# A change to a kernel

A Trainium2 kernel in raw Bass. Each change is traced through the code before it is run; then its result is given, and at the end why.

## The inputs

From the reference program:

~~~python
D_MODEL = 2048
BATCH = 1
SEQ = 256
DEPTH = 1
SSM_WIDTH = D_MODEL // 2
SSM_GROUP = 16
SSM_GROUPS = SSM_WIDTH // SSM_GROUP
SSM_STATE = 64
DT_MIN = 0.001
DT_MAX = 0.1
ATTN_HEADS = 8
HEAD_DIM = 128
ATTN_WIDTH = ATTN_HEADS * HEAD_DIM
MOBA_BLOCK = 256
MOBA_TOPK = 3
Q_BLOCK = 128
REL_BUCKETS = 32
REL_MAX_DIST = 128
D_FF = 4 * D_MODEL
N_MOD = 6
EPS = 1e-6
NEG_INF = -1e30
IN_WIDTH = SSM_WIDTH + 3 * ATTN_WIDTH + 2 * D_MODEL
D_RNN = 2048
N_RNN_BLOCKS = 8
RNN_BLOCK = D_RNN // N_RNN_BLOCKS
CONV_WIDTH = 4
LRU_C = 8.0
N_Q_HEADS = 32
N_KV_HEADS = 4
HEAD_DIM_2 = 64
Q_GROUP = N_Q_HEADS // N_KV_HEADS
WINDOW = 128
ATTN_BLOCK = 128
ROPE_THETA = 10000.0
D_FF_2 = 4 * D_MODEL
RMS_EPS = 1e-6
NEG_INF_2 = -1e30
IN_SPLITS = (D_RNN, D_RNN, N_Q_HEADS * HEAD_DIM_2, N_KV_HEADS * HEAD_DIM_2, N_KV_HEADS * HEAD_DIM_2, D_MODEL, D_MODEL)
IN_OFFSETS = tuple(int(o) for o in np.cumsum(IN_SPLITS)[:-1])
D_IN = int(sum(IN_SPLITS))
_drawn_inputs = setup_inputs
def setup_inputs(seed=0):
    out = dict(first_inputs(seed))
    for name, value in second_inputs(seed + 1).items():
        if name != "x":
            out[name + "_2"] = value
    return out
def setup_inputs(seed=0):
    import zlib
    import numpy as np
    out = dict(_drawn_inputs(seed))
    spreads = {}
    factors = {'rel_bias': 2.681,
     'norm_mix_g': 8.0,
     'ssm_a_re': 64.0,
     'ssm_a_im': 64.0,
     'ssm_log_dt': 64.0,
     'ssm_b_re': 64.0,
     'ssm_b_im': 64.0,
     'ssm_c_re': 64.0,
     'ssm_c_im': 64.0,
     'b_glu': 35.349,
     'norm_mlp_g': 5.078,
     'b_rg_a_2': 61.472,
     'b_rg_x_2': 8.0,
     'attn_sinks_2': 4.004,
     'conv_b_2': 3.519}
    for name, (base, spread) in spreads.items():
        noise = np.random.default_rng([zlib.crc32(name.encode()), seed]).standard_normal(out[name].shape)
        drawn = base * np.exp(spread * noise) if base else spread * noise
        out[name] = __import__('jax').numpy.asarray(drawn.astype(out[name].dtype))
    for name, factor in factors.items():
        out[name] = (out[name] * factor).astype(out[name].dtype)
    return out
~~~

## The kernel

This version passes the check below. Parts that the changes do not touch are left out, as marked.

~~~python
from contextlib import ExitStack
import math
import numpy as np
import concourse.bass as bass
from concourse import mybir
from concourse.alu_op_type import AluOpType as ALU
F32 = mybir.dt.float32
F32R = mybir.dt.float32r
I32 = mybir.dt.int32
ACT = mybir.ActivationFunctionType
AX = mybir.AxisListType.X
P = 128
T = 256
# ... lines 14 to 19 left out
NADA = 64
STAGES = 8
# ... lines 22 to 30 stand in the diff
MAGIC = 12582912.0
TWO_PI = 2.0 * math.pi
# ... lines 33 to 45 left out
def constants():
    ident = np.eye(P, dtype=np.float32)
# ... lines 48 to 56 left out
    part = np.zeros((P, 4), np.float32)
# ... lines 58 to 62 left out
    return {"c_ident": ident, "c_hot": hot, "c_neg": neg, "c_part": part, "c_flip": ident[::-1], "c_mask": mask, "c_same": np.tile(np.eye(32, dtype=np.float32), (4, 4)),
# ... lines 64 to 67 left out
    def one(self):
        self.n += 1
        return self.n
class Points:
    def __init__(self, sem, *names):
        self.sem = sem
        self.value = {name: i + 1 for i, name in enumerate(names)}
    def at(self, name):
        return self.sem, self.value[name]
# ... lines 77 to 89 left out
    def __init__(self, name, i, first, units, nk, operand, ready, freed, by_token=False):
        self.name, self.i, self.first, self.units, self.nk = name, i, first, units, nk
# ... lines 92 to 116 left out
def program(nc, ctx, I, out, scr_x, scr_b):
    def sb(name, shape, dt=F32):
        return ctx.enter_context(nc.sbuf_tensor(name, shape, dt))
    def sem(name):
        return ctx.enter_context(nc.semaphore(name))
# ... lines 122 to 125 left out
    with nc.sbuf_tensor("RF", [P, 16384], F32) as RF:
        pass
    R = sb("R", [P, 16384], F32R)
    F = sb("F", [P, 24576])
    ident = sb("ident", [P, P])
    ones = sb("ones", [P, P])
    cols = sb("cols", [P, 480])
    mod = sb("mod", [P, 96])
    der = sb("der", [P, 16, 16])
    part = sb("part", [P, 4])
# ... lines 136 to 138 left out
    aacc = sb("aacc", [P, 1024])
    PS = ctx.enter_context(nc.psum_tensor("PS", [P, 8, 512], F32))
    def fv(off, n):
        return F[:, off:off + n]
    def f3(off, k, n=T):
        return F[:, off:off + k * n].rearrange("p (k n) -> p k n", k=k)
    w2 = lambda n: I[n].rearrange("o a b -> (o a) b")
    rows = lambda n: I[n].rearrange("o (k p) -> (o k) p", p=P)
# ... lines 147 to 158 stand in the diff
    ct = F[:, CT:CT + 2048].rearrange("p (c f s) -> p c f s", c=2, f=8)
    ffr = F[:, FFR:FFR + 2048].rearrange("p (r n) -> p r n", r=2)
    C_C, C_G1, C_BADA = 0, 16, 32
    C_GM, C_GF, C_SD, C_BG = 128, 144, 160, 168
    C_PRE, C_POST, C_MPRE, C_MPOST, C_LAM = 176, 192, 208, 224, 240
    C_CW, C_CB, C_BA, C_BX = 256, 320, 336, 352
# ... lines 165 to 167 left out
    cact, A1, A2, hbg, spc, hba, hbx, eps = (dcol(i) for i in range(8))
    th_c, lam9, lam10, lamz, lamz2, lamq, eps2, gfp = dcol(8), dcol(9), dcol(10), dcol(11), dcol(12), dcol(13), dcol(14, 1), dcol(15)
# ... lines 170 to 173 left out
    mag, ec, es, fr, fi = (pv(i) for i in range(5))
    dt_, th_, a_, b_, c_, d_, g_ = (pv(i) for i in range(5, 12))
    ec2, es2, ar, ai, mag2, fr2, fi2 = dt_, th_, a_, b_, c_, d_, g_
# ... lines 177 to 181 left out
    ALONE = 6
    sv_of = lambda m: sv_[m % 2 if m < ALONE else m % 4]
# ... lines 184 to 190 stand in the diff
    ct2 = [x.rearrange("p (f s) -> p f s", f=8) for x in ct2_]
    xh_ = [RF[:, 10240:11264], RF[:, 11264:12288], *ct2_]
# ... lines 193 to 202 left out
    ss2, r1 = fv(8960, 256), fv(8704, 256)
# ... lines 204 to 221 left out
    acc_done, row_done, acc_folded = sem("acc_done"), sem("row_done"), sem("acc_folded")
    c_in, small_in, x_in, hot_in, bc_in, bias_in, rope_in = (sem(n) for n in (
        "c_in", "small_in", "x_in", "hot_in", "bc_in", "bias_in", "rope_in"))
    x2_in = [sem(f"x2_in{p}") for p in range(4)]
    x_saved, bias_saved, out_saved = sem("x_saved"), sem("bias_saved"), sem("out_saved")
# ... lines 227 to 235 stand in the diff
    c_masked, b_made, m_turned, m_copied = sem("c_masked"), sem("b_made"), sem("m_turned"), sem("m_copied")
    row_copied, row_turned, modrow, acc_turned, modacc = (sem(n) for n in (
        "row_copied", "row_turned", "modrow", "acc_turned", "modacc"))
    n1_scaled, n1_hi, h_ready = sem("n1_scaled"), sem("n1_hi"), sem("h_ready")
# ... lines 240 to 351 left out
    for x in panels:
        if x.two_sums:
            x.bank = 4 * (x.i % 2)
        elif x.name in ("o", "conv") or x.name == "ff2" and x.i < 12:
            x.bank = 2 * (x.i % 4)
        elif x.name in ("KV", "Q"):
            x.bank = 4
        elif x.name == "ff2":
            x.bank = 2 * (x.i % 2)
        else:
            x.bank = 2 * (order[id(x)] % 2)
    def passed(name, i):
# ... lines 364 to 380 stand in the diff
            if x.units < 8 or x.name in ("glu", "ps", "pa"):
                return n, 7
            if 2 <= x.ids.index(n) < 5 and (x.name != "ff1" or x.i > 1):
# ... lines 384 to 386 left out
    resume, closes = 0, []
# ... lines 388 to 402 left out
    TICKS += range(len(TAKEN), NW)
    def prepared(n):
        if n < 0:
            return [at_ada[n + NADA]] + [at_unit[i] for i in EARLY.get(n + NADA, ())]
        if n < len(TAKEN):
            return []
# ... lines 409 to 421 stand in the diff
            (at_unit[97], at_unit[440], pair(RAWN, V, V + 1024), (y_done, 16)))
    def time_of(j):
        return next((t for t in more if t[0] <= j < t[1]), None)
    place_of, latest = [], [-1] * STAGES
    for j in range(len(units)):
# ... lines 427 to 434 left out
    def words(j):
        i = slot(j)
        return raw[:, i, :] if i < RAWN else time_of(j)[2][i]
    def before(j):
        return users[slot(j)][nth[j] - 1] if nth[j] else None
    def consumed(j):
        kind, n = units[j][0], units[j][1]
# ... lines 442 to 446 left out
    def sync_program():
        for j, (kind, n, nk, src) in enumerate(units):
# ... lines 449 to 452 left out
            sp.dma_start(words(j).rearrange("p (k n) -> p k n", k=nk), src).then_inc(raw_in[slot(j)], 16)
# ... lines 454 to 456 left out
                sp.dma_start(out[0, i * P:(i + 1) * P, q * 512:q * 512 + 512], Xt[:, i, q * 512:q * 512 + 512]).then_inc(out_saved, 16)
        sp.wait_ge(out_saved, 128)
# ... lines 459 to 466 stand in the diff
            if free[b] is not None:
                pe.wait_ge(*free[b])
        def condition():
            pe.wait_ge(c_in, 32)
            pe.transpose(PS[:, 6, 0:16], S0[0:16, :], ident[0:16, 0:16]).then_inc(p_once.sem, 1)
        def columns():
            pe.wait_ge(small_in, 16 * 18)
            pe.wait_ge(*v_once.at("ldt"))
            for i, (S, n) in enumerate(((S0, 128), (S1, 128), (S2, 112), (S3, 96))):
                t = pe.transpose(PS[:, 7, i * 128:i * 128 + n], S[0:n, :], ident[0:n, 0:n])
            t.then_inc(p_once.sem, 1)
        def bias():
# ... lines 479 to 485 stand in the diff
            for f2 in range(8):
                bank = 4 + f2 % 3
                if f2 >= 3:
                    pe.wait_ge(x_copied, f2 - 2)
                for i in range(2):
                    for j in range(2):
                        kt = 2 * f2 + j
# ... lines 493 to 497 left out
        def stats(point, src, made, read, bank=4):
            pe.wait_ge(*made)
            pe.wait_ge(*v_once.at("ones"))
            wait_bank(bank)
            pe.matmul(PS[:, bank, 0:T], ones[:, :], src, start=True, stop=True).then_inc(p_once.sem, 1)
            free[bank] = read
        def stats_by_tile(point, ahead, first, read):
            pe.wait_ge(n_sum, ahead)
            pe.wait_ge(*v_once.at("ones"))
# ... lines 507 to 513 left out
        def x_sums():
            pe.wait_ge(*v_once.at("ones"))
            wait_bank(4)
            for p in range(4):
                pe.wait_ge(sq_done, p + 1)
                for m in range(4):
                    t = pe.matmul(PS[:, 4, 0:T], ones[:, :], fv(9216 + m * T, T), start=(p + m == 0), stop=(p == m == 3))
                t.then_inc(sq_used, 1)
                yield
# ... lines 523 to 556 stand in the diff
                t = pe.matmul(PS[:, bank, j:j + 1], a[:, j * P:j * P + P], ones[:, 0:1], start=True, stop=True)
            t.then_inc(acc_turned, 1)
            free[bank] = (modacc, g + 1)
            yield
# ... lines 561 to 567 stand in the diff
            free[bank] = (modacc, g + 1)
            yield
        def b_turn():
            pe.wait_ge(bc_in, 32)
            wait_bank(5)
            wait_bank(6)
            by_p = bnat.rearrange("r (m q) -> r m q", q=16)
            for q in range(16):
# ... lines 576 to 597 stand in the diff
                pe.wait_ge(c_masked, ci + 1)
                for half in range(2):
                    wait_bank(5 + half)
                    for j in range(4):
                        t = pe.transpose(PS[:, 5 + half, j * P:j * P + P], ct[:, ci, 4 * half + j, :], ident[:, :])
                    t.then_inc(m_turned, 1)
# ... lines 604 to 608 left out
            pe.wait_ge(m_copied, 12)
# ... lines 610 to 616 left out
            t.then_inc(m_turned, 1)
# ... lines 618 to 631 left out
        def ssm():
            pe.wait_ge(m_copied, 8)
# ... lines 634 to 687 left out
        def head(hd):
# ... lines 689 to 706 left out
            pe.matmul(PS[:, ba, 128:256], vn[:, 1, vh], pt[:, 256:384], start=False, stop=True,
                      skip_group_check=True).then_inc(av_done, 1)
# ... lines 709 to 727 left out
        def pair(pr):
# ... lines 729 to 734 left out
            hs = [slice(64 * x, 64 * x + 64) for x in range(2)]
# ... lines 736 to 756 left out
            for x in range(2):
                t = pe.matmul(PS[hs[x], ba[0], 128:256], fv(VN + 256 + kv * 64, 64), pt[:, 384 * x + 256:384 * x + 384], start=False, stop=True,
                              skip_group_check=True)
# ... lines 760 to 864 left out
        def side(n):
# ... lines 866 to 870 left out
            if n == -NADA + 25:
                bias()
            if n == X_SUMS:
# ... lines 874 to 890 stand in the diff
                new.append(bias_tiles())
            new += [head(hd) for hd in range(8) if n == HEAD_TICK[hd]]
            new += [turn_merged(*m) for m in merges(n)]
            if n == end_of["w_out", 3]:
                stats_by_tile("stat2", SQ_RES1 + 3, 0, a_once.at("std2"))
# ... lines 896 to 924 left out
    def vector_program():
        v = vec
        def setup():
            for k in range(4):
# ... lines 929 to 934 stand in the diff
            v.wait_ge(*a_once.at("th"))
            v.scalar_tensor_tensor(cact, th_c, 1.0, PS[:, 6, 0:16], ALU.add, ALU.mult).then_inc(v_own, 1)
            v.wait_ge(v_own, vt.one())
            v.tensor_scalar(cact, cact, 0.5, None, ALU.mult).then_inc(v_once.sem, 1)
# ... lines 939 to 942 left out
        def angles():
            v.wait_ge(*a_once.at("dt"))
# ... lines 945 to 947 left out
            v.wait_ge(*a_once.at("sin"))
            one_less_two_squares(ec).then_inc(v_once.sem, 1)
# ... lines 950 to 955 stand in the diff
            v.tensor_scalar(k, x, 1.0 / TWO_PI, MAGIC, ALU.mult, ALU.add).then_inc(v_own, 1)
# ... lines 957 to 967 left out
        def inverse(std):
            v.wait_ge(*a_once.at(std))
            v.reciprocal(rstd[:, :], rstd[:, :]).then_inc(v_once.sem, 1)
        def parameters():
# ... lines 972 to 976 left out
            v.wait_ge(*a_once.at("mag"))
            v.tensor_tensor(a_, mag, ec, ALU.mult).then_inc(v_own, 1)
# ... lines 979 to 981 left out
            v.tensor_tensor(b_, mag, es, ALU.mult).then_inc(v_own, 1)
# ... lines 983 to 1020 left out
            v.tensor_tensor(fi2, fi, ar, ALU.mult).then_inc(v_own, 1)
            v.wait_ge(v_own, vt.one())
            v.tensor_tensor(fi2, mag2, fi2, ALU.add).then_inc(v_own, 1)
            v.wait_ge(v_own, vt.one())
            v.tensor_tensor(mag2, mag, mag, ALU.mult).then_inc(v_once.sem, 1)
# ... lines 1026 to 1029 left out
        def softplus():
            lam = col(C_LAM)
            v.tensor_scalar(lam9, lam, -1.0, None, ALU.mult).then_inc(v_own, 1)
            v.wait_ge(v_own, vt.one())
            v.tensor_tensor(lam10, lam9, lam, ALU.min).then_inc(v_once.sem, 1)
            for i in range(3):
                yield
            v.wait_ge(*a_once.at("lam"))
# ... lines 1038 to 1053 left out
            v.tensor_scalar(lam9, lam9, 0.0, None, ALU.max).then_inc(v_own, 1)
            v.wait_ge(v_own, vt.one())
# ... lines 1056 to 1088 stand in the diff
                for s in range(2):
                    t = v.tensor_scalar(spread[:, ci, :, s, :], csr[:, ci, :].rearrange("p (f n) -> p f n", f=8),
                                        part[:, 1 + s:2 + s], 1.0 if ci == 0 else -1.0, ALU.mult, ALU.mult)
# ... lines 1092 to 1095 left out
            bc = lambda x: x.unsqueeze(2).broadcast_to([P, 32, 32])
# ... lines 1097 to 1100 left out
            v.wait_ge(m_copied, 12)
            v.wait_ge(m_turned, 13)
            v.tensor_tensor(t0, c1, bc(ai), ALU.mult)
            v.tensor_tensor(n0, c0, bc(ar), ALU.mult).then_inc(v_own, 1)
            made = vt.one()
            yield
            v.wait_ge(v_own, made)
            v.tensor_tensor(n0, n0, t0, ALU.add)
            yield
            v.tensor_tensor(t1, c0, bc(ai), ALU.mult)
            v.tensor_tensor(n1, c1, bc(ar), ALU.mult).then_inc(v_own, 1)
            made = vt.one()
            yield
            v.wait_ge(v_own, made)
            v.tensor_tensor(n1, n1, t1, ALU.subtract).then_inc(v_once.sem, 1)
# ... lines 1116 to 1122 stand in the diff
            v.wait_ge(v_own, vt.one())
            v.wait_ge(*v_once.at("rstd1"))
            v.wait_ge(*a_once.at("b"))
            for n in range(10):
                if n > 1:
                    k = 8 * q + n - 2
                    v.wait_ge(n1_hi, k + 1)
                    v.scalar_tensor_tensor(h.lo(k), tile(k), mod[:, k:k + 1], h.hi(k).bitcast(F32),
                                           ALU.add, ALU.subtract).then_inc(h_ready, 1)
                if n < 8:
                    k = 8 * q + n
                    if n > 2:
                        v.wait_ge(h_ready, k - 2)
                    v.scalar_tensor_tensor(tile(k), X3[:, k, :], A1[:, k:k + 1], rstd1, ALU.mult, ALU.mult).then_inc(n1_scaled, 1)
                if n == 9:
                    yield
# ... lines 1139 to 1153 stand in the diff
            v.wait_ge(y_done, 16)
# ... lines 1155 to 1161 stand in the diff
            yield
            yield
            v.wait_ge(acc_turned, g + 1)
            for q in range(4):
                rows_, sums = slice(32 * q, 32 * q + 32), PS[32 * q:32 * q + 32, bank, 0:32].rearrange("p (k b) -> p b k", b=4)
                t = v.tensor_tensor(mod[rows_, o:o + 8], sums[:, q, :], cols[rows_, C_BADA + o:C_BADA + o + 8], ALU.add)
            t.then_inc(modacc, 1)
        def ssm():
            for i in range(16):
# ... lines 1171 to 1188 left out
                v.tensor_tensor(bu[:, :, 1, :], bu[:, :, 1, :], z[:, :, 1, :], ALU.subtract).then_inc(v_own, 1)
# ... lines 1190 to 1219 left out
        def head(hd):
# ... lines 1221 to 1245 left out
            v.tensor_tensor(ya.lo(hd), PS[:, ba, 0:256], ya.hi(hd).bitcast(F32), ALU.subtract).then_inc(ya_ready, 1)
        def glu(p, x):
# ... lines 1248 to 1252 left out
            for half in range(2):
# ... lines 1254 to 1257 left out
                if half or p:
                    v.wait_ge(glu_v, 2 * p + half)
# ... lines 1260 to 1265 left out
            v.scalar_tensor_tensor(ys.lo(4 * p, 4), full, 0.5, ys.hi(4 * p, 4).bitcast(F32), ALU.mult, ALU.subtract).then_inc(ys_ready, 1)
            yield
        def banks(x):
            return PS[:, x.bank:x.bank + 2, :].rearrange("p a n -> p (a n)")
        def both_halves(x):
# ... lines 1271 to 1278 stand in the diff
                if i == 0:
                    v.wait_ge(h_ready, 16)
                    v.wait_ge(x_saved, 16)
                v.wait_ge(*a_once.at("part%d" % (2 + i)))
# ... lines 1283 to 1291 left out
        def gate2(x, off, off1, done, made, op, n0):
# ... lines 1293 to 1295 left out
            v.wait_ge(made, 4)
# ... lines 1297 to 1302 left out
            v.scalar_tensor_tensor(op.lo(4 * x.i, 4), turned_bank(x.i), 0.5, op.hi(4 * x.i, 4).bitcast(F32), ALU.mult, ALU.subtract).then_inc(mg_ready, 1)
# ... lines 1304 to 1383 left out
        def rope_tables():
            two = lambda a: a.rearrange("p (j n) -> p j n", j=2)
# ... lines 1386 to 1540 left out
        def rope(x):
# ... lines 1542 to 1563 left out
        def pair(pr):
# ... lines 1565 to 1587 left out
            two = lambda a: a.rearrange("p (a b) -> p a b", a=2)
# ... lines 1589 to 1679 left out
        def finale():
# ... lines 1681 to 1685 left out
            v.wait_ge(*a_once.at("stdf"))
# ... lines 1687 to 1691 left out
            for q in range(4):
                v.wait_ge(*((f_scaled, q + 1) if q < 3 else (o3_scaled, 1)))
                for i in range(2):
                    c = slice(q * 512, q * 512 + 512)
                    og = Ot[:, i, c] if q < 3 else og3[:, i, :]
# ... lines 1697 to 1716 stand in the diff
                v.scalar_tensor_tensor(a, r, cact[:, kt:kt + 1], a, ALU.mult, ALU.add).then_inc(acc_done, 1)
        def main(n):
            if n == -NADA:
                setup()
            for j in prepared(n):
                kind, i = units[j][0], units[j][1]
                if kind == "acc":
                    partial_sum(i, j)
                elif kind == "w":
                    v.wait_ge(hi_done, i + 1)
                    v.tensor_tensor(wlo[:, i % SPN, :], words(j), whi[:, i % SPN, :].bitcast(F32), ALU.subtract).then_inc(lo_done, 1)
        def side(n):
# ... lines 1729 to 1731 left out
            if n == -NADA + 10:
                angles()
            if n == -NADA + 13:
                new.append(parameters())
# ... lines 1736 to 1750 stand in the diff
                new.append(ssm())
            new += [gelu(ft) for ft in range(8) if n == phase_tick(13 + 8 * ft)]
# ... lines 1753 to 1808 left out
    def scalar_program():
        a = act
        def setup():
            a.dma_start(ident[:, :], I["c_ident"]).then_inc(c_in, 16)
# ... lines 1813 to 1818 stand in the diff
            a.activation(th_c, PS[:, 6, 0:16], ACT.Tanh, scale=0.5).then_inc(a_once.sem, 1)
        def columns():
            a.wait_ge(*p_once.at("cols"))
            for i, n in enumerate((128, 128, 112, 96)):
                t = a.copy(cols[:, i * 128:i * 128 + n], PS[:, 7, i * 128:i * 128 + n])
            t.then_inc(a_once.sem, 1)
            a.wait_ge(*a_once.at("cols"))
            a.activation(dt_, col(C_LD, 32), ACT.Exp).then_inc(a_once.sem, 1)
            a.wait_ge(*v_once.at("mag_arg"))
            a.activation(mag, a_, ACT.Exp).then_inc(a_once.sem, 1)
            a.wait_ge(*v_once.at("angle"))
            a.activation(es, th_, ACT.Sin)
            a.activation(ec, th_, ACT.Sin, scale=0.5).then_inc(a_once.sem, 1)
        def x_copies():
            for f2 in range(8):
                a.wait_ge(x_turned, f2 + 1)
# ... lines 1835 to 1842 stand in the diff
                    a.wait_ge(sq_used, p)
                a.activation(fv(9216, 1024), fv(XT + p * 1024, 1024), ACT.Square).then_inc(sq_done, 1)
                yield
                yield
        def b_copy():
# ... lines 1848 to 1854 stand in the diff
                yield
                yield
        def bias_save():
            a.wait_ge(*v_once.at("bias"))
            a.dma_start(scr_b, negr[0:8, :]).then_inc(bias_saved, 16)
        def x_save():
            a.wait_ge(x_copied, 8)
            a.dma_start(scr_x, fv(XT, 4096)).then_inc(x_saved, 16)
        def deviation(point):
            made = {"std1": (sq_used, 4), "std2": p_once.at("stat2"), "std4": p_once.at("stat4")}[point]
            a.wait_ge(*made)
            a.activation(rstd[:, :], PS[:, 4, 0:T], ACT.Sqrt, scale=1.0 / D, bias=eps[:, 0:1]).then_inc(a_once.sem, 1)
        def lambda_exp():
            yield
            a.wait_ge(*v_once.at("lam"))
# ... lines 1870 to 1893 stand in the diff
                for half in range(2):
                    n += 1
                    a.wait_ge(m_turned, n)
                    a.copy(ct[:, ci, 4 * half:4 * half + 4, :], PS[:, 5 + half, :].rearrange("p (a n) -> p a n", a=4)).then_inc(m_copied, 1)
# ... lines 1898 to 1900 left out
            a.wait_ge(m_turned, 13)
            a.copy(fv(SW, 256), PS[:, 6, 0:256]).then_inc(m_copied, 1)
        def norm1(q):
            for n in range(8):
                k = 8 * q + n
                a.wait_ge(n1_scaled, k + 1)
                a.activation(h.hi(k), norm_tile(k), ACT.Identity, bias=mod[:, k:k + 1]).then_inc(n1_hi, 1)
# ... lines 1908 to 1910 left out
        def copied(x, dst, done):
            a.wait_ge(*passed(x.name, x.i))
            a.copy(dst, banks(x)).then_inc(done, 1)
# ... lines 1914 to 2049 left out
        def convolve(x):
# ... lines 2051 to 2062 left out
            for m in range(4):
                k = 4 * p + m
                t = a.activation(xc3[:, k, :], full[:, m * T:m * T + T], ACT.Identity, scale=cols[:, C_CW + 48 + k:C_CW + 49 + k],
                                 bias=cols[:, C_CB + k:C_CB + k + 1])
# ... lines 2067 to 2186 left out
        def turned_x():
            for j in range(8):
                i, q = j % 2, j // 2
                a.wait_ge(f_turned, j + 1)
                a.copy(Xt[:, i, q * 512:q * 512 + 512], PS[:, 4 + j % 4, :]).then_inc(f_copied, 1)
# ... lines 2192 to 2198 left out
        def finale():
            a.wait_ge(*v_once.at("ms"))
            a.activation(rsf, rsf, ACT.Sqrt, scale=1.0 / D, bias=eps[:, 0:1]).then_inc(a_once.sem, 1)
        def main(n):
            if n == -NADA:
                setup()
            for j in prepared(n):
                if units[j][0] == "w":
# ... lines 2207 to 2210 left out
                    a.activation(whi[:, i % SPN, :], words(j), ACT.Copy).then_inc(hi_done, 1)
        def side(n):
# ... lines 2213 to 2223 left out
            if n == NEARLY + 1:
                x_save()
            if n == SOFTPLUS_TICK:
# ... lines 2227 to 2235 stand in the diff
            if n in NORM1:
                new.append(norm1(NORM1.index(n)))
# ... lines 2238 to 2511 left out
~~~

## The check

Each version is built for the chip and then run in the instruction-level simulator with its race detector on. The run must end, and the outputs must be finite and agree with the reference within bounds. A version can fail by a data race, a semaphore race, a deadlock, NaN or inf, wrong values, a read of memory that it has not written, or a refusal by the build. The simulator fills memory that was never written with NaN and refuses most reads of bytes that still belong to an earlier tile. The race detector takes semaphore waits and drains, with what follows from them, as order. Queue order serves between TensorE's matmuls and transposes, except in the row-tile case below; on another engine it does not order a compute instruction's write after an earlier compute instruction's read, whatever the distance. It also counts as data races, when nothing orders them, two engines on one PSUM bank and 32-partition quadrant, reads included; two matmuls from different row tiles of one tiling mode into one bank and quadrant; and two Pool instructions in which different Q7 cores both read or both write the same 16 partitions, the cores being counted from each operand's start partition. A wait on an engine's compute instruction covers its earlier compute instructions. Most reads of SBUF or PSUM bytes last written under another tensor's name are refused, padding included.

## Change 1, to the kernel above

~~~diff
--- before.py
+++ after.py
@@ -22,9 +22,10 @@
 ADAP = ((20, 0), (78, 16), (84, 21), (101, 29), (185, 96), (207, 96), (300, 128))
 LAG = 2
 HALF = 128
-NEARLY = 19
-TAKEN = {37 + n * 26 // 15: n for n in range(16)}
-EARLY = {a - 3: (n,) for a, n in TAKEN.items()} | {61 + n: (16 + n,) for n in range(3)}
+NTAKEN = 17
+NEARLY = NTAKEN + 3
+TAKEN = {33: 0} | {36 + n * 27 // (NTAKEN - 1): n + 1 for n in range(NTAKEN - 1)}
+EARLY = {31: (0,)} | {a - 3: (n,) for a, n in TAKEN.items() if n} | {61 + n: (NTAKEN + n,) for n in range(3)}
 NWIDE = 56
 NXN = 16
 SSM0 = 24
@@ -147,12 +148,13 @@
     XT, GA, GB, U, E0, STG, BB, SW, XN, LB, CT = 0, 0, 4096, 8192, 10240, 12288, 14336, 14336, 17408, 17408, 19456
     Q, K, V, BH, AW, GLT, XR, FFR = 10240, 12288, 14336, 16384, 18432, 20880, 10240, 0
     XC, Q2, KK, VN, ROT, GW, AWK2, GT, O = 0, 4096, 14336, 15360, 16384, 17408, 20480, 14336, 4096
+    X2 = 21504
     S0, S1, S2, S3 = (fv(STG + 128 * i, 128) for i in range(4))
     ldt = fv(STG + 512, 2)
     relb, hot, negr = fv(STG + 516, 8), fv(STG + 524, 384), fv(STG + 908, 384)
     xn = f3(XN, 2, D)
     csr = f3(BB + 1024, 2, 512)
-    bnat, bsr = fv(XN, 2048), F[:, BB:BB + 1024].rearrange("p (q c t) -> p q c t", q=16, c=2)
+    bnat, bsr = fv(X2, 2048), F[:, BB:BB + 1024].rearrange("p (q c t) -> p q c t", q=16, c=2)
     X3, u3, xr3, xc3, O3 = f3(XT, 16), f3(U, 8), f3(XR, 16), f3(XC, 16), f3(O, 16)
     q3, k3, bh, vn = f3(Q, 8), f3(K, 8), f3(BH, 8), f3(U, 2, 1024)
     lb = F[:, LB:LB + 2048].rearrange("p (c f s) -> p c f s", c=2, f=8)
@@ -184,7 +186,6 @@
     ptmp2 = quad(SW + 2560)
     ptmp16 = fv(16384, 1024).rearrange("p (k n) -> p k n", k=16)
     u_even, u_odd = (u3.rearrange("p f (c e) -> p f e c", e=2)[:, :, e, :] for e in range(2))
-    X2 = 21504
     turned32, folded, same = fv(X2, 1024), fv(X2 + 1024, 32), fv(X2 + 1056, P)
     lb2 = fv(X2, 2048).rearrange("p (c f s) -> p c f s", c=2, f=8)
     ct2_ = [fv(X2 + 2048, 1024), RF[:, 15360:16384]]
@@ -227,9 +228,9 @@
     v_own, a_own, g_own = sem("v_own"), sem("a_own"), sem("g_own")
     vt, at, gt_ = Tally(), Tally(), Tally()
     v_once = Points(sem("v_once"), "ones", "eps", "eps2", "cact", "ldt", "mag_arg", "angle", "turn", "turn2", "f", "f2",
-                    "bias", "gfp", "rstd1", "ct2", "ga0", "ga1", "ga2", "A2", "rstd2", "angle2", "rope", "lam", "spc", "ss2", "rstd3", "r1", "y", "rstd4",
+                    "bias", "row0", "gfp", "rstd1", "ct2", "ga0", "ga1", "ga2", "A2", "rstd2", "angle2", "rope", "lam", "spc", "ss2", "rstd3", "r1", "y", "rstd4",
                     "rs4", "ms", "msr", "rstdf")
-    a_once = Points(sem("a_once"), "th", "cols", "dt", "mag", "sin", "std1", "b", "part0", "part1", "part2", "part3", "part4", "std2", "sin2", "lam", "std3", "std3b",
+    a_once = Points(sem("a_once"), "th", "cols", "dt", "mag", "sin", "b", "std1", "part0", "part1", "part2", "part3", "part4", "std2", "sin2", "lam", "std3", "std3b",
                     "std4", "stdf")
     p_once = Points(sem("p_once"), "c", "cols", "b", "bias", "stat2", "stat3", "stat3b", "stat4", "stat4b")
     x_turned, x_copied, sq_done, sq_used = sem("x_turned"), sem("x_copied"), sem("sq_done"), sem("sq_used")
@@ -364,17 +365,16 @@
         return unit_done, end_of[name, i] + 1
     wada = w2("w_ada")
     units = []
-    acc_groups = [(1, 0), (1, 1), (2, 0), (2, 1), (3, 0), (3, 1), (4, 0), (4, 1), (5, 0), (5, 1)]
+    acc_groups = [(2, 0), (2, 1), (3, 0), (3, 1), (4, 0), (4, 1), (5, 0), (5, 1)]
     def ada_src(g, q, kt):
         return wada[kt * P:(kt + 1) * P, g * D + q * 1024:g * D + q * 1024 + 1024].rearrange("p (k n) -> p k n", k=1)
     def weight_unit(n):
         return "w", n, 4 if panel_of[n].nk == 4 else 2, unit_src[n]
     for a in range(NADA):
-        kt, q = a % 32 // 2, a // 32
-        units.append(("acc", 16 * q + kt, 1, ada_src(1, q, kt)) if a % 2 == 0 else ("row", 16 * q + kt, 1, ada_src(0, q, kt)))
+        units.append(("row", a, 1, ada_src(a % 2, a // 32, a % 32 // 2)))
         units += [weight_unit(n) for n in EARLY.get(a, ())]
     NSTART = len(units)
-    extra = [("acc", 32 + 16 * n + kt, 1, ada_src(g, q, kt)) for n, (g, q) in enumerate(acc_groups[2:]) for kt in range(16)]
+    extra = [("acc", 16 * n + kt, 1, ada_src(g, q, kt)) for n, (g, q) in enumerate(acc_groups) for kt in range(16)]
     def close_at(n):
         while True:
             x = panel_of[n]
@@ -409,13 +409,15 @@
         first = max(NSTART, at_unit[min(n - 1 + LOOK, NW - 1)] + 1)
         return range(first, at_unit[min(n + LOOK, NW - 1)] + 1)
     acc_tick = {units[j][1]: n for n in TICKS for j in prepared(n) if units[j][0] == "acc"}
-    close_tick = [-32, len(TAKEN)] + [n for n, bank in closes]
-    assert all(acc_tick[16 * g + 15] < close_tick[g] for g in range(2, 10))
-    close_bank = [4, 4] + [bank for n, bank in closes]
+    close_tick = [n for n, bank in closes]
+    assert all(acc_tick[16 * g + 15] < close_tick[g] for g in range(8))
+    close_bank = [bank for n, bank in closes]
     row_bank, row_close_bank = (0, 7), (2, 5)
     rstd1 = PS[:, 4, T:2 * T]
     def norm_tile(k):
-        return PS[:, ((2, 3, 5) if k < 8 else (5, 6, 7))[k % 8 % 3], 0:T]
+        if k < 8:
+            return PS[:, 2 + k % 4 // 2, k % 2 * T:k % 2 * T + T]
+        return PS[:, (5, 6, 7)[k % 8 % 3], 0:T]
     pair = lambda i, a, b: {i: fv(a, 1024), i + 1: fv(b, 1024)}
     tables, outputs = pair(RAWN, E0, E0 + 1024), pair(RAWN + 2, CT, CT + 1024)
     more = ((0, NXN, tables, None), (NXN, NWIDE, {**tables, **outputs}, (x_copied, 8)), (NWIDE, NSTART, outputs, (x_copied, 8)),
@@ -459,8 +461,10 @@
         sp.wait_ge(x_saved, 16)
         sp.wait_ge(bias_saved, 16)
     X_TURN, COLUMNS, X_SUMS = -NADA + 6, -NADA + 10, -NADA + 12
-    B_TURN, MATRICES, MATRICES_C = -NADA + 24, -NADA + 40, len(TAKEN) + 4
-    ROW_CLOSE, NORM1 = [-32, len(TAKEN)], [-31, len(TAKEN) + 1]
+    B_TURN, MATRICES_C = -NADA + 11, len(TAKEN) + 2
+    MATRIX = (-NADA + 17, -NADA + 18, -NADA + 19, -NADA + 37)
+    MATRIX_TURN = (-NADA + 23, -NADA + 26, -NADA + 30, -NADA + 40)
+    ROW_CLOSE, NORM1 = [-33, len(TAKEN)], [-32, len(TAKEN) + 1]
     def tensor_program():
         free = {b: (h_ready, 8) if b in (2, 3) else None for b in range(8)}
         def wait_bank(b):
@@ -479,7 +483,7 @@
             pe.wait_ge(hot_in, 64)
             pe.wait_ge(*a_once.at("cols"))
             pe.matmul(PS[0:8, 7, 0:384], relb[0:32, :], hot[0:32, :], start=True, stop=True).then_inc(p_once.sem, 1)
-            free[7] = v_once.at("bias")
+            free[7] = v_once.at("row0")
         def x_turn():
             pe.wait_ge(x_in, 32)
             pe.wait_ge(*v_once.at("cact"))
@@ -523,34 +527,34 @@
                 yield
             free[4] = a_once.at("std1")
         def row_matmuls(n, j):
-            q, kt = n // 16, n % 16
+            q, g, kt = n // 32, n % 2, n % 32 // 2
             pe.wait_ge(*landed(j))
             if n == 0:
                 pe.wait_ge(*v_once.at("cact"))
-            if q and kt == 0:
+            if n == 32:
                 wait_bank(row_bank[1])
             for part in range(4):
                 o = 32 * part
-                t = pe.matmul(PS[o:o + 1, row_bank[q], 0:T], cact[:, kt:kt + 1], words(j)[:, part * T:part * T + T],
-                              start=(kt == 0), stop=(kt == 15))
+                t = pe.matmul(PS[o:o + 1, row_bank[q], g * T:g * T + T], cact[:, kt:kt + 1], words(j)[:, part * T:part * T + T],
+                              start=(n % 32 == 0), stop=(kt == 15), skip_group_check=True)
             t.then_inc(row_done, 1)
         def row_close(q):
             bank = row_close_bank[q]
             pe.wait_ge(row_copied, q + 1)
             if q:
                 wait_bank(bank)
-                wait_bank(bank + 1)
-            for j in range(8):
-                half, c = j % 2, j // 2
-                o = 32 * half
-                t = pe.matmul(PS[:, bank + half, c:c + 1], aacc[o:o + 1, c * P:c * P + P], ones[o:o + 1, 0:1], start=True, stop=True)
+            for g in range(2):
+                for c in range(2):
+                    o = 512 * q + T * g + P * c
+                    t = pe.matmul(PS[:, bank, 8 * g + 4 * c:8 * g + 4 * c + 4], aacc[:, o:o + P], ident[:, 0:P:32],
+                                  start=(g + c == 0), stop=True, skip_group_check=True)
             t.then_inc(row_turned, 1)
             if q:
                 for bank in (4, 5, 6, 7):
                     free[bank] = (h_ready, 16)
             yield
         def acc_close(g, bank):
-            a = fv(U + 1024 * g, 1024) if g < 2 else aacc[:, :]
+            a = aacc[:, :]
             pe.wait_ge(acc_done, 16 * g + 16)
             wait_bank(bank)
             for j in range(8):
@@ -561,7 +565,7 @@
         def acc_fold(g, bank):
             yield
             yield
-            pe.wait_ge(acc_folded, g - 2)
+            pe.wait_ge(acc_folded, g)
             pe.wait_ge(bias_in, 16 * 10)
             wait_bank(bank)
             pe.matmul(PS[:, bank, 0:32], same, folded, start=True, stop=True).then_inc(acc_turned, 1)
@@ -576,22 +580,15 @@
                 t = pe.transpose(PS[:, 5 + q // 8, q % 8 * 64:q % 8 * 64 + 64], by_p[0:64, :, q], ident[0:64, 0:64])
             t.then_inc(p_once.sem, 1)
             free[5] = free[6] = a_once.at("b")
-        def matrices():
-            for i in range(4):
-                yield
-            n = 0
-            for k in (2, 3, 0, 1):
-                xh = xh_[k].rearrange("p (f s) -> p f s", f=8)
-                pe.wait_ge(b_made, n // 2 + 1)
-                for half in range(2):
-                    wait_bank(5 + half)
-                    for j in range(4):
-                        t = pe.transpose(PS[:, 5 + half, j * P:j * P + P], xh[:, 4 * half + j, :], ident[:, :])
-                    t.then_inc(m_turned, 1)
-                    n += 1
-                    free[5 + half] = (m_copied, n)
-                    yield
-                yield
+        def matrix(m):
+            xh = xh_[(2, 3, 0, 1)[m]].rearrange("p (f s) -> p f s", f=8)
+            pe.wait_ge(b_made, m + 1)
+            for half in range(2):
+                wait_bank(5 + half)
+                for j in range(4):
+                    t = pe.transpose(PS[:, 5 + half, j * P:j * P + P], xh[:, 4 * half + j, :], ident[:, :])
+                t.then_inc(m_turned, 1)
+                free[5 + half] = (m_copied, 2 * m + half + 1)
         def matrices_c():
             n = 8
             for ci in range(2):
@@ -874,17 +871,15 @@
                 new.append(x_sums())
             if n == B_TURN:
                 b_turn()
-            if n == NORM1[0]:
-                free[5] = h_ready, 8
-            if n == MATRICES:
-                new.append(matrices())
-            if n == MATRICES_C + 1:
+            if n in MATRIX_TURN:
+                matrix(MATRIX_TURN.index(n))
+            if n == MATRICES_C + 2:
                 new.append(matrices_c())
             if n == SSM0:
                 new.append(ssm())
             for g, t in enumerate(close_tick):
                 if n == t:
-                    new.append((acc_close if g < 3 else acc_fold)(g, close_bank[g]))
+                    new.append((acc_fold if g else acc_close)(g, close_bank[g]))
             if n in ROW_CLOSE:
                 new.append(row_close(ROW_CLOSE.index(n)))
             if n == end_of["k", 0] + 2:
@@ -929,6 +924,7 @@
                 t = v.memset(xh_[k], 0.0)
             t.then_inc(v_own, 1)
             vt.one()
+            v.memset(PS[:, row_bank[0], :], 0.0)
             v.memset(ones[:, :], 1.0).then_inc(v_once.sem, 1)
             v.memset(eps, 1e-6).then_inc(v_once.sem, 1)
             v.memset(eps2, 1e-12).then_inc(v_once.sem, 1)
@@ -950,6 +946,7 @@
         def bias():
             v.wait_ge(*p_once.at("bias"))
             v.tensor_tensor(negr[0:8, :], PS[0:8, 7, 0:384], negr[0:8, :], ALU.add).then_inc(v_once.sem, 1)
+            v.memset(PS[:, row_bank[1], :], 0.0).then_inc(v_once.sem, 1)
             v.tensor_tensor(gfp, gfc, col(C_PRE), ALU.mult).then_inc(v_once.sem, 1)
         def reduce_angle(x, k):
             v.wait_ge(v_own, vt.one())
@@ -1056,33 +1053,30 @@
             v.scalar_tensor_tensor(lam9, lamq, 2.0, lam9, ALU.mult, ALU.add).then_inc(v_own, 1)
             v.wait_ge(v_own, vt.one())
             v.tensor_scalar(spc, lam9, -4.0, None, ALU.mult).then_inc(v_once.sem, 1)
-        def matrices():
+        def matrix(n):
+            k = (2, 3, 0, 1)[n]
             m_ = fv(18432, 1024).rearrange("p (c t q) -> p c t q", c=2, t=32)
             bc = lambda x: x.unsqueeze(2).broadcast_to([P, 32, 16])
             bre, bim = (bsr[:, :, i, :].rearrange("p q t -> p t q") for i in range(2))
-            v.wait_ge(*a_once.at("b"))
-            v.wait_ge(x_copied, 8)
-            v.wait_ge(*v_once.at("f2"))
-            for n, k in enumerate((2, 3, 0, 1)):
-                a, b, op = ((bre, bim, ALU.subtract), (bim, bre, ALU.add))[k % 2]
-                if n:
-                    v.wait_ge(b_made, n)
-                cr, cm = (fr, fi) if k < 2 else (fr2, fi2)
-                xh = xh_[k].rearrange("p (t s q) -> p t s q", t=32, s=2)
-                v.tensor_tensor(m_[:, 0], a, bc(cr), ALU.mult)
-                yield
-                v.tensor_tensor(m_[:, 1], b, bc(cm), ALU.mult).then_inc(v_own, 1)
-                made = vt.one()
-                yield
-                v.wait_ge(v_own, made)
-                for s in range(2):
-                    hs = slice(64 * s, 64 * s + 64)
-                    t = v.tensor_tensor(xh[hs, :, s, :], m_[hs, 0], m_[hs, 1], op)
-                t.then_inc(b_made, 1)
-                yield
+            a, b, op = ((bre, bim, ALU.subtract), (bim, bre, ALU.add))[k % 2]
+            if n == 0:
+                v.wait_ge(*a_once.at("b"))
+                v.wait_ge(x_copied, 8)
+                v.wait_ge(*v_once.at("f2"))
+            else:
+                v.wait_ge(b_made, n)
+            cr, cm = (fr, fi) if k < 2 else (fr2, fi2)
+            xh = xh_[k].rearrange("p (t s q) -> p t s q", t=32, s=2)
+            v.tensor_tensor(m_[:, 0], a, bc(cr), ALU.mult)
+            v.tensor_tensor(m_[:, 1], b, bc(cm), ALU.mult).then_inc(v_own, 1)
+            v.wait_ge(v_own, vt.one())
+            for s in range(2):
+                hs = slice(64 * s, 64 * s + 64)
+                t = v.tensor_tensor(xh[hs, :, s, :], m_[hs, 0], m_[hs, 1], op)
+            t.then_inc(b_made, 1)
         def matrices_c():
             spread = F[:, CT:CT + 2048].rearrange("p (c f s n) -> p c f s n", c=2, f=8, s=2)
-            v.wait_ge(row_done, 32)
+            v.wait_ge(row_done, 64)
             v.wait_ge(bc_in, 64)
             v.wait_ge(hot_in, 64)
             for ci in range(2):
@@ -1116,7 +1110,6 @@
         def norm1(q):
             s8 = slice(8 * q, 8 * q + 8)
             tile = norm_tile
-            v.wait_ge(modacc, q + 1)
             v.wait_ge(modrow, q + 1)
             v.scalar_tensor_tensor(A1[:, s8], mod[:, 16 + 8 * q:24 + 8 * q], 1.0, cols[:, C_G1 + 8 * q:C_G1 + 8 * q + 8],
                                    ALU.add, ALU.mult).then_inc(v_own, 1)
@@ -1139,15 +1132,20 @@
         def factor1():
             v.wait_ge(*a_once.at("std1"))
             v.reciprocal(rstd1, rstd[:, :]).then_inc(v_once.sem, 1)
-        def modulation(kind, g):
-            o = 8 * g if kind == "row" else acc_groups[g][0] * 16 + acc_groups[g][1] * 8
-            two = lambda a: a.rearrange("p (h c) -> p h c", h=2)
-            b = row_close_bank[g] if kind == "row" else close_bank[g]
-            sums = PS[:, b:b + 2, 0:4] if kind == "row" else two(PS[:, b, 0:8])
-            yield
-            v.wait_ge(*((row_turned, g + 1) if kind == "row" else (acc_turned, g + 1)))
-            v.tensor_tensor(two(mod[:, o:o + 8]), sums, two(cols[:, C_BADA + o:C_BADA + o + 8]),
-                            ALU.add).then_inc(modrow if kind == "row" else modacc, 1)
+        def rows_added(q):
+            yield
+            v.wait_ge(row_turned, q + 1)
+            for g in range(2):
+                o = 16 * g + 8 * q
+                by_part = lambda a: a.rearrange("p (r c) -> p r c", r=4)
+                sums = PS[:, row_close_bank[q], 8 * g:8 * g + 8].rearrange("p (c r) -> p r c", c=2)
+                t = v.tensor_tensor(by_part(mod[:, o:o + 8]), sums, by_part(cols[:, C_BADA + o:C_BADA + o + 8]), ALU.add)
+            t.then_inc(modrow, 1)
+        def modulation(g):
+            o = acc_groups[g][0] * 16 + acc_groups[g][1] * 8
+            yield
+            v.wait_ge(acc_turned, g + 1)
+            v.tensor_tensor(mod[:, o:o + 8], PS[:, close_bank[g], 0:8], cols[:, C_BADA + o:C_BADA + o + 8], ALU.add).then_inc(modacc, 1)
         def folding(g):
             o = acc_groups[g][0] * 16 + acc_groups[g][1] * 8
             bank = close_bank[g]
@@ -1155,7 +1153,7 @@
             v.wait_ge(acc_done, 16 * g + 16)
             v.transpose(turned32, aacc[:, :]).then_inc(v_own, 1)
             v.wait_ge(v_own, vt.one())
-            if g > 3:
+            if g > 1:
                 v.wait_ge(acc_turned, g)
             v.tensor_reduce(folded, turned32.rearrange("p (b c) -> p b c", c=32), AX, ALU.add).then_inc(acc_folded, 1)
             yield
@@ -1271,8 +1269,6 @@
             i = x.i
             v.wait_ge(*passed(x.name, i))
             if x.name == "u":
-                if i == 0:
-                    v.wait_ge(acc_turned, 2)
                 v.wait_ge(*a_once.at("part%d" % i))
                 v.tensor_tensor(fv(U + 1024 * i, 1024), banks(x), half_sum(i), ALU.add).then_inc(evac_v["u"], 1)
             else:
@@ -1697,20 +1693,16 @@
                     v.scalar_tensor_tensor(Xt[:, i, c], og, rsf[:, i:i + 1], Xt[:, i, c], ALU.mult, ALU.add).then_inc(f_out, 1)
         def partial_sum(idx, j):
             g, kt = idx // 16, idx % 16
-            a = fv(U + 1024 * g, 1024) if g < 2 else aacc[:, :]
+            a = aacc[:, :]
             r = words(j)
             v.wait_ge(*landed(j))
             if kt == 0:
                 if g == 0:
-                    v.wait_ge(*v_once.at("cact"))
+                    v.wait_ge(row_turned, 2)
                 elif g == 1:
-                    v.wait_ge(sq_used, 4)
-                elif g == 2:
-                    v.wait_ge(row_turned, 2)
-                elif g == 3:
-                    v.wait_ge(acc_turned, 3)
+                    v.wait_ge(acc_turned, 1)
                 else:
-                    v.wait_ge(acc_folded, g - 3)
+                    v.wait_ge(acc_folded, g - 1)
                 v.tensor_scalar(a, r, cact[:, 0:1], None, ALU.mult).then_inc(acc_done, 1)
             else:
                 v.wait_ge(acc_done, idx)
@@ -1736,15 +1728,15 @@
             if n == -NADA + 28:
                 bias()
                 factor1()
-            if n == MATRICES:
-                new.append(matrices())
+            if n in MATRIX:
+                matrix(MATRIX.index(n))
             if n == MATRICES_C:
                 new.append(matrices_c())
             for g, t in enumerate(close_tick):
                 if n == t:
-                    new.append(modulation("acc", g) if g < 3 else folding(g))
+                    new.append(folding(g) if g else modulation(g))
             if n in ROW_CLOSE:
-                new.append(modulation("row", ROW_CLOSE.index(n)))
+                new.append(rows_added(ROW_CLOSE.index(n)))
             if n in NORM1:
                 new.append(norm1(NORM1.index(n)))
             if n == SSM0:
@@ -1813,6 +1805,8 @@
             a.dma_start(S0[0:16, :], rows("c")).then_inc(c_in, 16)
             for i in range(2):
                 a.dma_start(xn[:, i, :], I["x"][0, i * P:(i + 1) * P, :]).then_inc(x_in, 16)
+            for i, name in enumerate(("ssm_b_re", "ssm_b_im")):
+                a.dma_start(bnat[32 * i:32 * i + 32, :], I[name].rearrange("o (t s) n p -> (o t) (s n p)", s=2)).then_inc(bc_in, 16)
             a.wait_ge(*v_once.at("eps"))
             a.activation(der[:, 14, 1:2], eps[:, 0:1], ACT.Tanh)
             a.wait_ge(*p_once.at("c"))
@@ -1835,8 +1829,6 @@
                 a.copy(fv(XT + f2 * 512, 512), PS[:, 4 + f2 % 3, :]).then_inc(x_copied, 1)
                 if f2 % 2:
                     yield
-            for i, name in enumerate(("ssm_b_re", "ssm_b_im")):
-                a.dma_start(bnat[32 * i:32 * i + 32, :], I[name].rearrange("o (t s) n p -> (o t) (s n p)", s=2)).then_inc(bc_in, 16)
             a.wait_ge(x_copied, 8)
             for p in range(4):
                 if p:
@@ -1848,7 +1840,6 @@
             a.wait_ge(*p_once.at("b"))
             a.copy(fv(BB, 1024), PS[:, 5:7, :].rearrange("p a n -> p (a n)")).then_inc(a_once.sem, 1)
         def c_loads():
-            a.wait_ge(m_turned, 8)
             for i, name in enumerate(("ssm_c_re", "ssm_c_im")):
                 a.dma_start(csr[:, i, :].rearrange("q (f n) -> q f n", f=8),
                             I[name].rearrange("o (f g) p n -> (o g p) f n", g=8)).then_inc(bc_in, 16)
@@ -1870,24 +1861,13 @@
             a.activation(lam10, lam10, ACT.Exp).then_inc(a_once.sem, 1)
             warm_sqrt()
         def row_copy(q):
-            a.wait_ge(row_done, 16 * q + 16)
-            if q:
-                a.wait_ge(row_turned, q)
-            for part in range(4):
-                o = part // 2 * 32
-                t = a.copy(aacc[o:o + 1, part % 2 * T:part % 2 * T + T], PS[32 * part:32 * part + 1, row_bank[q], 0:T])
-            t.then_inc(row_copied, 1)
-        def matrices():
-            for i in range(4):
-                yield
-            n = 0
-            for m, ci in ((lb2, 0), (lb2, 1), (lb, 0), (lb, 1)):
-                for half in range(2):
-                    n += 1
-                    a.wait_ge(m_turned, n)
-                    a.copy(m[:, ci, 4 * half:4 * half + 4, :], PS[:, 5 + half, :].rearrange("p (a n) -> p a n", a=4)).then_inc(m_copied, 1)
-                    yield
-                yield
+            a.wait_ge(row_done, 32 * q + 32)
+            a.copy(aacc[:, 512 * q:512 * q + 512], PS[:, row_bank[q], :]).then_inc(row_copied, 1)
+        def matrix(n):
+            m, ci = ((lb2, 0), (lb2, 1), (lb, 0), (lb, 1))[n]
+            for half in range(2):
+                a.wait_ge(m_turned, 2 * n + half + 1)
+                a.copy(m[:, ci, 4 * half:4 * half + 4, :], PS[:, 5 + half, :].rearrange("p (a n) -> p a n", a=4)).then_inc(m_copied, 1)
         def matrices_c():
             n = 8
             for ci in range(2):
@@ -2227,9 +2207,9 @@
                 new.append(lambda_exp())
             if n == X_SUMS + 8:
                 deviation("std1")
-            if n == MATRICES:
-                new.append(matrices())
-            if n == MATRICES_C + 1:
+            if n in MATRIX_TURN:
+                matrix(MATRIX_TURN.index(n))
+            if n == MATRICES_C + 2:
                 new.append(matrices_c())
             if n in (-33, -1):
                 row_copy(0 if n == -33 else 1)
~~~

### Trace

1. The diff, hunk by hunk.
- Constants: `NTAKEN = 17`, `NEARLY = 20`, `TAKEN` keys 33, 36..61; `EARLY` gains tick 31.
- `X2` moves up; `bnat` moves from `XN` to `X2` (F 21504:23552).
- Points: `row0` follows `bias`; `b` now precedes `std1`.
- All 64 ada units become "row" units; `acc_groups` drops to 8; `close_tick` and `close_bank` shrink.
- `norm_tile(k<8)` uses halves of banks 2 and 3.
- Ticks: `B_TURN` -53, `MATRIX` -47,-46,-45,-27, `MATRIX_TURN` -41,-38,-34,-24, `ROW_CLOSE` [-33,17], `NORM1` [-32,18], `MATRICES_C` 19.
- TensorE: `free[7]` = `row0`; `row_matmuls` keeps two groups in one bank; `row_close` uses `ident[:, 0:P:32]`; `acc_close`, `acc_fold` re-indexed; `matrix(m)`; `free[5] = h_ready, 8` removed.
- VectorE: memsets of banks 0 and 7; `matrix(n)`; `row_done` 64; `modacc` wait dropped from `norm1`; `rows_added`; `partial_sum` waits.
- ScalarE: b loads move into `setup`; `c_loads` loses `wait_ge(m_turned, 8)`; `row_copy` is one whole-bank copy; `matrix(n)`.

2. Row accumulation. n=0: q=0, g=0, kt=0, `start=True`, four matmuls on quadrants 0..3, columns 0:256. n=1: g=1, kt=0, `start=False`, columns 256:512. Does it add onto stale data? The Trainium skill, "PSUM — Partial Sum Buffer", states that a first matmul clears the bits of the whole bank on the written quadrants, and a later one overwrites where the bit is clear. So n=1 overwrites; n=2 (g=0, kt=1) adds. n=31 and n=63 end the groups; n=32 restarts in bank 7. The groups use disjoint columns, as that page requires.

3. Bank memsets. Bank 0: the memset precedes the `cact` increment on VectorE, and n=0 does `pe.wait_ge(*v_once.at("cact"))`; ordered. Bank 7: the memset follows `tensor_tensor(negr[0:8, :], PS[0:8, 7, 0:384], ...)` on VectorE, which reads those bytes:
`v.tensor_tensor(negr[0:8, :], PS[0:8, 7, 0:384], negr[0:8, :], ALU.add).then_inc(v_once.sem, 1)`
`v.memset(PS[:, row_bank[1], :], 0.0).then_inc(v_once.sem, 1)`
`row_bank[1]` is 7, so the memset writes partitions 0:128, columns 0:512 of bank 7, which contains partitions 0:8, columns 0:384. Does anything order the write after the read? No `wait_ge` stands between the two lines. The read increments `v_once` to `bias`, but the only printed wait on that point is ScalarE's `bias_save`. The check's rule says queue order outside TensorE does not order a compute instruction's write after an earlier compute instruction's read. This is a write-after-read race on VectorE, present on every schedule, at tick -36.

4. Is something met before tick -36? The b loads: two increments of 16 on `bc_in` in `setup`; `b_turn` waits for 32 at tick -53. `c_loads` adds two more. With `wait_ge(m_turned, 8)` gone, can the c loads fill the count of 32? The tick of `c_loads` is left out. If it follows `b_copy`, that function's wait on `p_once` point `b` orders the new increments after TensorE's wait for 32. If it precedes it, a semaphore race would arise. The printed lines do not decide this. `csr` (15360:16384) does not overlap `bsr` (14336:15360).

5. `bnat` at 21504:23552. `xn` covers 17408:21504 and `ct` 19456:21504, so neither overlaps. `lb2` shares the bytes: ScalarE writes it after `m_turned` 1, which follows `b_turn` on TensorE, and a wait on an engine's compute instruction covers its earlier compute instructions. `ct2_[0]`, memset in `setup`, starts at 23552, just past the end. The read of `by_p[0:64]` matches the 64 rows loaded.

6. Banks 5 and 6 at `b_turn`. `x_turn` uses banks 4, 5, 6 with f2=7 in bank 5 and f2=5 in bank 6. `b_turn` calls `wait_bank(5)` and `wait_bank(6)`; what `x_turn` sets in `free` is left out (lines 493 to 497). The old tick was 13 later and followed `x_sums`, so this place has less cover now, but it stays undecided.

7. Point order. `Points` count increments in issue order. `std1` is issued at `X_SUMS + 8` = -44; `b_copy` would follow `B_TURN` -53, which agrees with `b` before `std1`, though its tick is left out. On VectorE `bias`, `row0`, `gfp` are three increments in that order, then `rstd1` from `factor1`; this matches the list. `matrix(0)` at -47 waits on `f2`, from `parameters` started at -51; the yields of that generator are left out, so a self-wait cannot be tested.

8. `matrix` on three engines. VectorE n=0..3 raises `b_made` to 1..4; each n>0 waits `b_made` n before rewriting `m_`, which closes the reuse. `m_` lies in `xn`, and `x_copied` 8 covers those reads. TensorE m waits `b_made` m+1; `free` becomes `m_copied` 1,2 for m=0 and 7,8 for m=3. ScalarE waits `m_turned` 2n+half+1, the same values. `matrices_c` resumes at n=8, consistent. The writes to `lb` (17408:19456) for n=2,3 overlap `m_` (18432:19456): `lb[:, 1]` is that range, written at n=3 after `m_turned` 7, hence after `b_made` 4; `lb[:, 0]` is 17408:18432 and clear of it.

9. `row_copy` and `row_close`. The copy waits `row_done` 32 and 64, reads the whole bank, every byte written by a memset or matmul, and fills disjoint halves of `aacc`. `row_close` computes `aacc[:, o:o+128].T @ ident[:, 0:P:32]`: output column `part` holds partition 32·part. Element index is 256·part+128·c+p, so the mod column is 2·part+c; `by_part` (r=4, c=2) and `sums` "(c r) -> r c" agree. g=0 gives mod 0:8, g=1 gives 16:24, both under `modrow`, so the dropped `modacc` wait is replaced. Zeros on the other partitions keep the product finite.

10. `norm_tile`: k=0,1 bank 2; k=2,3 bank 3; k=4,5 bank 2. VectorE writes tile 1 at n=1 with no wait (only n>2 waits), while ScalarE reads tile 0 in the same bank after `n1_scaled` 1. Two engines on bank 2, same quadrants: a bank conflict at tick -32. Tile 3 waits only `h_ready` 1, while ScalarE reads tile 2 in bank 3. A second fault of the same kind, later than step 3.

11. Accumulator counts: `acc_fold` g=1 waits `acc_folded` 1; `partial_sum` g=2 waits `acc_folded` 1, g=1 waits `acc_turned` 1, g=0 waits `row_turned` 2. These shift by two groups consistently.

12. Weighing. Step 3 shows an unordered write after a read on bank 7 at tick -36, certain on every schedule; step 10 shows a bank conflict at tick -32. Steps 4, 6 and 7 are open on unprinted lines and only possible. The forecast is a data race, first at the memset of bank 7.

Verdict before the run: it fails with a data race (chance of passing: 4 in 100).

### Result

The version failed with a data race.

~~~text
RaceCondition: Single-core race (core 0)
WRITE(PS) without proper synchronization with prior op READ(PS) which is DVE instruction #63, but this WRITE is only synchronized with DVE instructions through #60.
Prior Instruction I-22590 : DVE TensorTensor wait:S[p_once]>=4 out=[dt.float32@F_set+13196:[[24576, 8], [1, 384]]] in=[dt.float32@PS_set+3584:[[4096, 8], [1, 384]], dt.float32@F_set+13196:[[24576, 8], [1, 384]]] op=AluOpType.add  update:S[v_once]++1
Current Instruction I-22591 : DVE Memset out=[dt.float32@PS_set+3584:[[4096, 128], [1, 512]]] mode=Const constant=0  update:S[v_once]++1
~~~

## Trying a fix

Step 3 found it: offset 3584 is bank 7 times 512, the READ is I-22590 (DVE #63), and memset I-22591 is synchronized only through #60. The memset needs a wait on `bias`. Step 10's bank sharing in `norm_tile` is mended too, by alternating banks 2 and 3.

~~~diff
--- before.py
+++ after.py
@@ -417,5 +417,5 @@
     def norm_tile(k):
         if k < 8:
-            return PS[:, 2 + k % 4 // 2, k % 2 * T:k % 2 * T + T]
+            return PS[:, 2 + k % 2, k % 4 // 2 * T:k % 4 // 2 * T + T]
         return PS[:, (5, 6, 7)[k % 8 % 3], 0:T]
     pair = lambda i, a, b: {i: fv(a, 1024), i + 1: fv(b, 1024)}
@@ -947,4 +947,5 @@
             v.wait_ge(*p_once.at("bias"))
             v.tensor_tensor(negr[0:8, :], PS[0:8, 7, 0:384], negr[0:8, :], ALU.add).then_inc(v_once.sem, 1)
+            v.wait_ge(*v_once.at("bias"))
             v.memset(PS[:, row_bank[1], :], 0.0).then_inc(v_once.sem, 1)
             v.tensor_tensor(gfp, gfc, col(C_PRE), ALU.mult).then_inc(v_once.sem, 1)
~~~

The wait counts the increment of the read just issued, so it orders the memset without deadlock or a changed count. Alternating banks keep ScalarE on tile k-1 away from VectorE on tiles k-2 and k; bytes return after four tiles, which the `h_ready` wait covers. The earlier `b_turn` and `c_loads` rest on left-out lines and could still hide a race. A pass is more likely than not. Chance of passing: 77 in 100.

The patched version passed the check.

The run confirms that the patched version passes the check; it was not run on a chip. The wait cures the fault. All of the change stays, except that neighbouring tiles now lie in different banks. By the code the `norm_tile` hunk mends a second fault, but it was not run alone, so no run proves that.

## Why change 1 failed

The deciding rule comes from the check: outside TensorE, queue order does not order a compute instruction's write after an earlier compute instruction's read. Before the change `bias()` had no VectorE write to that bank after the read, and `free[7] = v_once.at("bias")` held back TensorE's next use.

The Trainium skill, "VectorE: DVE Perf Modes", measures stale data for a same-engine read after a write. Whether a write can overtake an earlier read is unsettled, so harm on a chip is too.

The trace in hindsight. Step 3 decided it.

Step 10 has two false phrases. "(only n>2 waits)" is wrong, since at n=2 VectorE waits for `n1_hi` 1; that tile 1 is written at n=1 with no wait is true. "Tile 3 waits only `h_ready` 1" is wrong too. At n=3 VectorE first waits for `n1_hi` 2 as well. That covers ScalarE's read of tile 1, not of tile 2, so the conflict on bank 3 stands by the code. The message does not report this second fault, which was not run alone. The patched version does not have it, since neighbouring tiles alternate between banks 2 and 3.

Steps 4, 6 and 7 rested on left-out lines. The patched version keeps the change's `c_loads`, `b_turn` and point order, and it passed, which closes those doubts for the simulator only.

To carry over. When a change adds a write on an engine other than TensorE, such as a VectorE memset of PSUM, look at that engine's earlier instructions that read those bytes. Before such a memset, when the earlier read is a compute instruction's, there must be a semaphore wait that covers the read, on it or on a later compute instruction of that engine, or a drain, or an order that follows from these; the check does not accept queue order there.
